# A change to a kernel

A Trainium2 kernel in Tile for eight cores. Each change is traced through the code before it is run; then its result is given, and at the end why.

## The inputs

From the reference program:

~~~python
D_MODEL = 1024
BATCH = 1
SEQ = 2048
DEPTH = 1
HEAD_DIM = 64
GLA_WIDTH = 3 * D_MODEL // 8
HGRN_WIDTH = 3 * D_MODEL // 8
MLSTM_WIDTH = D_MODEL - GLA_WIDTH - HGRN_WIDTH
GLA_HEADS = GLA_WIDTH // HEAD_DIM
GLA_DK = HEAD_DIM // 2
GLA_GATE_RANK = 16
GLA_GATE_TAU = 16.0
HGRN_HEADS = HGRN_WIDTH // HEAD_DIM
HGRN_DK = HEAD_DIM
MLSTM_HEADS = MLSTM_WIDTH // HEAD_DIM
MLSTM_CONV = 4
D_FF = 4 * D_MODEL
CHUNK = 64
EPS = 1e-6
IN_SPLITS = (GLA_HEADS * GLA_DK, GLA_HEADS * GLA_DK, GLA_WIDTH, GLA_GATE_RANK, GLA_WIDTH,
             HGRN_HEADS * HGRN_DK, HGRN_HEADS * HGRN_DK, HGRN_WIDTH, HGRN_WIDTH,
             2 * MLSTM_WIDTH, MLSTM_WIDTH, MLSTM_HEADS, MLSTM_HEADS, MLSTM_WIDTH)
D_IN = sum(IN_SPLITS)
IN_OFFSETS = tuple(int(o) for o in np.cumsum(IN_SPLITS)[:-1])
kernel_name = 'hybrid_gla_hgrn2_mlstm_adaln_trunk'
_first_inputs = setup_float32
_narrow_inputs = setup_float32
~~~

The reference program's inputs, by name, type and shape, before any split over the cores:

~~~text
x: bfloat16 [1, 2048, 1024]
c: bfloat16 [1, 1024]
w_ada: bfloat16 [1, 1024, 6144]
b_ada: bfloat16 [1, 6144]
norm_mix: bfloat16 [1, 1024]
norm_mlp: bfloat16 [1, 1024]
w_in: bfloat16 [1, 1024, 3736]
gla_w_gate: bfloat16 [1, 16, 192]
gla_b_gate: bfloat16 [1, 192]
gla_norm: bfloat16 [1, 64]
hgrn_lb_logits: bfloat16 [1, 384]
hgrn_norm: bfloat16 [1, 64]
mlstm_conv: bfloat16 [1, 4, 512]
mlstm_gate_b: bfloat16 [1, 8]
mlstm_norm: bfloat16 [1, 256]
w_out: bfloat16 [1, 1024, 1024]
w_ff1: bfloat16 [1, 1024, 4096]
w_ff2: bfloat16 [1, 4096, 1024]
final_norm: bfloat16 [1024]
~~~

## The kernel

This version passes the check below. Parts that the changes do not touch are left out, as marked.

~~~python
import ml_dtypes
import numpy as np
from concourse import bass, mybir
A = mybir.AluOpType
AF = mybir.ActivationFunctionType
AX = mybir.AxisListType
BF = mybir.dt.bfloat16
F32 = mybir.dt.float32
U16 = mybir.dt.uint16
NCORE = 8
T = 256
EPS = 1e-6
PAYW = 514
PIECES = ((0, 2), (64, 2), (128, 4), (160, 4), (192, 4), (224, 4))
BFN = ml_dtypes.bfloat16
def input_shard_spec():
    ax = ("core_a", "core_b", "hbm")
    return {"w_ada": (None, ax, None), "c": (None, ax)}
def _tables():
    p = np.arange(128)
    ident = np.eye(128, dtype=np.float32)
    ii = np.arange(32)[None, :]
    jj = (p % 32)[:, None]
    lv = [jj == ii]
    for l in range(5):
        B = 1 << l
# ... lines 27 to 50 left out
def kernel(tc, ins, outs):
    nc = tc.nc
    V, S, G, PE = nc.vector, nc.scalar, nc.gpsimd, nc.tensor
# ... lines 54 to 60 left out
    pairs_t = nc.inline_tensor(pairs_np)
    groups = [list(range(8))]
    def link(a, b, cls):
        tc.add_manual_dep(a.ins, b.ins.name, mybir.DependencyInfo(cls, mybir.DependencyReason.DATA), reason="order")
    def dep(a, b):
        link(a, b, mybir.DependencyClass.Sync)
    def order(a, b):
        link(a, b, mybir.DependencyClass.NoSync)
    phase = [None, []]
    def act(*a, **k):
        i = S.activation(*a, **k)
        if phase[0] is not None:
            order(i, phase[0])
        phase[1].append(i)
        return i
    def table(name):
        t = S.preload_act_table_set(name)
        for i in phase[1]:
            order(t, i)
        phase[0], phase[1] = t, []
    loads = []
    def wload(dst, src, after=None):
        i = nc.sync.dma_start(out=dst, in_=src)
        if len(loads) >= 3:
            dep(i, loads[-3])
        if after is not None:
            dep(i, after)
        loads.append(i)
        return i
    with tc.sbuf_pool(name="wts", bufs=10) as wp, tc.sbuf_pool(name="per", bufs=1) as per, \
            tc.psum_pool(name="psz", bufs=4) as pz, tc.psum_pool(name="pss", bufs=1) as pss:
        def zt(shape=(128, 512), dt=F32):
            return pz.tile(list(shape), dt, name="z", tag="z")
        def st(g, shape=(128, 2, 512), dt=F32):
            return pss.tile(list(shape), dt, name=f"sc{g}", tag=f"sc{g}")
        def wtile(cols):
            return wp.tile([128, 8, cols], BF, name="w", tag="w")
        cb = per.tile([128, 1], BF, name="cb")
        idb = per.tile([128, 128], BF, name="idb")
        R0 = per.tile([64, 128], BF, name="R0")
        R1 = per.tile([16, 128], BF, name="R1")
        big = per.tile([128, 324], BF, name="big")
        small = per.tile([4, 388], F32, name="small")
        negb = per.tile([68, 512], BF, name="negb")
        cm = per.tile([128, 24], F32, name="cm")
        wgp = per.tile([17, 6, 64], BF, name="wgp")
        gb0 = per.tile([4, 2], BF, name="gb0")
        wg = per.tile([128, 8, 96], BF, name="wg")
        xtm = per.tile([128, 2, 1024], BF, name="xtm")
        nc.sync.dma_start(out=cb[:], in_=ins["c"][0, :].rearrange("(p o) -> p o", o=1))
        S.dma_start(out=idb[:], in_=id_t[:, :])
        table("natural_log_exp_and_others")
        V.memset(wgp[:], 0.0)
        V.memset(wg[:], 0.0)
        ada1 = wtile(256)
        ada1f = ada1[:].rearrange("p k f -> p (k f)")
        nc.sync.dma_start(out=ada1f, in_=ins["w_ada"][0, :, 0:2048])
        pid = nc.sync.partition_id()
        early = tc.sbuf_pool(name="early", bufs=1)
        ep = early.__enter__()
        xh = ep.tile([3, 1024], BF, name="xh")
        xsrc = ins["x"][0, bass.ds(pid * T, T), :].rearrange("(a p) f -> p a f", p=128)
        nc.sync.dma_start(out=xtm[:, 0, :], in_=xsrc[:, 0, :])
        nc.sync.dma_start(out=xtm[:, 1, :], in_=xsrc[:, 1, :])
        prev = (pid + 7) % 8
        nc.sync.dma_start(out=xh[:], in_=ins["x"][0, :, :].rearrange("(c r) f -> c r f", r=T)[bass.ds(prev, 1), T - 3:T, :].rearrange("o r f -> (o r) f"))
        S.dma_start(out=R0[0:48, :], in_=ins["b_ada"][0, :].rearrange("(a f) -> a f", f=128))
        w_in = ins["w_in"][0, :, :].rearrange("(k p) f -> p k f", p=128)
        nc.sync.dma_start(out=R0[48:56, :], in_=ins["norm_mix"][0, :].rearrange("(a f) -> a f", f=128))
        nc.sync.dma_start(out=R0[56:64, :], in_=ins["norm_mlp"][0, :].rearrange("(a f) -> a f", f=128))
        onesb = per.tile([128, 128], BF, name="onesb")
        onesf = per.tile([128, 256], F32, name="onesf")
        epst = per.tile([128, 1], F32, name="epst")
        G.memset(onesb[:], 1.0)
        G.memset(onesf[:], 1.0)
        V.memset(epst[:], EPS)
        gl = per.tile([17, T], BF, name="gl")
        GT = per.tile([96, T], F32, name="GT")
        Lh = per.tile([68, T], BF, name="Lh")
        acc = [per.tile([128, 2, 6, 32], BF, name=f"acc{g}") for g in range(2)]
        V.memset(gl[:], 1.0)
        V.memset(GT[:], 0.0)
        V.memset(Lh[:], 0.0)
        for g in range(2):
            V.memset(acc[g][:], 0.0)
        ST = [per.tile([128, 2, 6, 128], BF, name=f"ST{g}") for g in range(2)]
        for g in range(2):
            G.memset(ST[g][:], 0.0)
        Q0 = per.tile([128, 3, T], BF, name="q0", tag="q0")
        K0 = per.tile([128, 3, T], BF, name="k0", tag="k0")
        sgc = per.tile([128, 1], F32, name="sgc")
        cond = per.tile([128, 1], BF, name="cond")
        V.tensor_scalar(sgc[:], cb[:], -80.0, None, A.max)
        sgc_i = act(sgc[:], sgc[:], AF.Exp, scale=-1.0)
        V.tensor_scalar(sgc[:], sgc[:], 1.0, None, A.add)
        V.reciprocal(sgc[:], sgc[:])
        cond_i = V.tensor_tensor(cond[:], cb[:], sgc[:], A.mult)
        for t in (Q0, K0):
            order(V.memset(t[:], 0.0), cond_i)
        def modpart(w, n, nm):
            p = zt()
            for u in range(n):
                mm_i = PE.matmul(p[:, u:u + 1], w[:, u * 128:(u + 1) * 128], cond[:], start=True, stop=True, skip_group_check=True)
            ml = per.tile([128, n], F32, name=nm + "l")
            mg = per.tile([128, 8, n], F32, name=nm + "g")
            fin = V.tensor_copy(ml[:], p[:, 0:n])
            with tc.collective(replica_groups=groups, shared_outs=[mg[:]], sems=1) as cc:
                (rs,) = cc.sems
                inc = cc.remote_dma_broadcast_einops(mg[:], ml[:], remote_sem=rs, repeat="R p f -> S p R f")
                cc.wait_inc(rs, inc, acquire=[mg[:]])
            return mg, fin, mm_i
        mg1, mod1, mod1m = modpart(ada1f, 16, "m1")
        def wcols(a, b, after=None):
            t = wtile(b - a)
            wload(t[:, 0:4, :], w_in[:, 0:4, a:b], after)
            wload(t[:, 4:8, :], w_in[:, 4:8, a:b], after)
            return t
        nc.sync.dma_start(out=R1[:], in_=ins["mlstm_conv"][0, :, :].rearrange("t (a f) -> (t a) f", f=128))
        w_gqk = wtile(384)
        wload(w_gqk[:, 0:4, :], w_in[:, 0:4, 0:384], mod1)
        nc.sync.dma_start(out=wg[:, :, 0:16], in_=w_in[:, :, 768:784])
        nc.sync.dma_start(out=wg[:, :, 32:36], in_=w_in[:, :, 3472:3476])
        nc.sync.dma_start(out=wg[:, :, 64:68], in_=w_in[:, :, 3476:3480])
        wload(w_gqk[:, 4:8, :], w_in[:, 4:8, 0:384])
        nc.sync.dma_start(out=wgp[0:16, :, 0:32], in_=ins["gla_w_gate"][0, :, :].rearrange("r (h f) -> r h f", f=32))
        nc.sync.dma_start(out=wgp[16:17, :, 0:32], in_=ins["gla_b_gate"][0:1, :].rearrange("o (h f) -> o h f", f=32))
        nc.sync.dma_start(out=gb0[:], in_=ins["mlstm_gate_b"][0, :].rearrange("(s h) -> h s", h=4))
        nc.sync.dma_start(out=big[:], in_=big_t[:, :])
        w_hf = wcols(1552, 1936)
        w_hq = wcols(1168, 1552)
        nc.sync.dma_start(out=small[:], in_=small_t[:, :])
        nc.sync.dma_start(out=negb[:], in_=neg_t[:, :])
        nc.sync.dma_start(out=cm[:], in_=core_t[bass.ds(pid, 1), :, :].rearrange("o p f -> (o p) f"))
        ada2 = wp.tile([128, 8, 512], BF, name="w", tag="w")
        ada2f = ada2[:].rearrange("p k f -> p (k f)")
        wload(ada2f[:, 0:2048], ins["w_ada"][0, :, 2048:4096])
        wload(ada2f[:, 2048:4096], ins["w_ada"][0, :, 4096:6144])
        w_mqk = wcols(2704, 3216)
        w_gv = wcols(384, 768)
        w_hi = wcols(1936, 2320)
        w_m = wcols(3216, 3736)
        w_gg = wcols(784, 1168)
        w_ho = wcols(2320, 2704)
        col0p = zt((128, 1024), BF)
        PE.transpose(col0p[:, 0:64], R0[:], idb[0:64, 0:64])
        col0 = per.tile([128, 64], F32, name="col0")
        V.tensor_copy(col0[:], col0p[:, 0:64])
        col1p = zt((128, 1024), BF)
        PE.transpose(col1p[:, 0:16], R1[:], idb[0:16, 0:16])
        col1 = per.tile([128, 16], F32, name="col1")
        col1_i = V.tensor_copy(col1[:], col1p[:, 0:16])
        c_conv = 0
        warm = st(1)
        for i in range(20):
            i = PE.matmul(warm[:, i % 2, 0:128], idb[:], idb[:], start=True, stop=True, skip_group_check=True)
            order(i, mod1m)
        W = 260
        hT = per.tile([128, 8, W], BF, name="hT", tag="hT")
        V.memset(hT[:, :, 0:1], 0.0)
        ssh = ep.tile([3, 1], F32, name="ssh")
        jk = ep.tile([128, 1024], BF, name="jk")
        jk2 = ep.tile([128, 1024], BF, name="jk2")
        jkh = ep.tile([3, 1024], BF, name="jkh")
        xs = ep.tile([128, 2, 1024], BF, name="xs")
        xhs = ep.tile([3, 1024], BF, name="xhs")
        xsum = [ep.tile([128, 2], F32, name=f"xsum{a}") for a in range(2)]
        for a in range(2):
            order(S.activation(jk[:, a * 512:a * 512 + 512], xtm[:, a, 0:512], AF.Square, accum_out=xsum[a][:, 0:1]), sgc_i)
            order(V.scalar_tensor_tensor(jk2[:, a * 512:a * 512 + 512], xtm[:, a, 512:1024], 1.0, xtm[:, a, 512:1024], A.mult, A.mult, accum_out=xsum[a][:, 1:2]), cond_i)
            V.tensor_tensor(xsum[a][:, 0:1], xsum[a][:, 0:1], xsum[a][:, 1:2], A.add)
        tpx = [zt((128, 4, 256), BF), st(0, (128, 4, 256), BF), zt((128, 4, 256), BF)]
        slot = [(0, 0), (0, 1), (0, 2), (0, 3), (1, 0), (2, 0), (2, 1), (2, 2)]
        for a in range(2):
            act(xsum[a][:, 0:1], xsum[a][:, 0:1], AF.Ln, scale=1.0 / 1024, bias=epst[:])
            xe_i = act(xsum[a][:, 0:1], xsum[a][:, 0:1], AF.Exp, scale=-0.5)
            V.tensor_scalar(xs[:, a, :], xtm[:, a, :], xsum[a][:, 0:1], None, A.mult)
            for k in range(8):
                PE.transpose(tpx[slot[k][0]][:, slot[k][1], a * 128:(a + 1) * 128], xs[:, a, k * 128:(k + 1) * 128], idb[:])
        mod1s = per.tile([128, 16], F32, name="mod1s")
        V.tensor_reduce(mod1s[:], mg1[:].rearrange("p r u -> p u r"), AX.X, A.add)
        V.tensor_tensor(mod1s[:], mod1s[:], col0[:, 0:16], A.add)
        sh1 = mod1s[:, 0:8]
        gs1 = per.tile([128, 8], F32, name="gs1")
        gs1_i = V.scalar_tensor_tensor(gs1[:], mod1s[:, 8:16], 1.0, col0[:, 48:56], A.add, A.mult)
        order(col1_i, gs1_i)
        for k in range(8):
            if k < 5:
                last_hT = V.tensor_scalar(hT[:, k, 4:260], tpx[slot[k][0]][:, slot[k][1], :], gs1[:, k:k + 1], sh1[:, k:k + 1], A.mult, A.add)
            else:
                S.activation(hT[:, k, 4:260], tpx[2][:, slot[k][1], :], AF.Identity, scale=gs1[:, k:k + 1], bias=sh1[:, k:k + 1])
        idf = per.tile([128, 128], F32, name="idf")
        V.tensor_copy(idf[:], idb[:])
        lvm = per.tile([128, 6, 32], U16, name="lvm")
        lv_i = V.tensor_copy(lvm[:], big[:, 0:192].rearrange("p (a b) -> p a b", b=32))
        caus = big[:, 192:320]
        oneh = per.tile([128, 4], F32, name="oneh")
        order(lv_i, last_hT)
        on_i = V.tensor_copy(oneh[:], big[:, 320:324])
        order(on_i, last_hT)
        order(S.activation(jkh[:], xh[:], AF.Square, accum_out=ssh[:]), xe_i)
        act(ssh[:], ssh[:], AF.Ln, scale=1.0 / 1024, bias=epst[0:3, :])
        act(ssh[:], ssh[:], AF.Exp, scale=-0.5)
# ... lines 263 to 266 left out
        hh0 = ep.tile([128, 8, 3], F32, name="hh0")
        V.tensor_tensor(hh0[:], tph[:, :, 0:3], gs1[:].unsqueeze(2).to_broadcast([128, 8, 3]), A.mult)
        V.tensor_tensor(hT[:, :, 1:4], hh0[:], sh1.unsqueeze(2).to_broadcast([128, 8, 3]), A.add)
        early.__exit__(None, None, None)
        mid = tc.sbuf_pool(name="mid", bufs=1, reuse_waits="tile")
        mp = mid.__enter__()
        Q = [Q0, mp.tile([128, 3, T], BF, name="q1", tag="q1")]
        K = [K0, mp.tile([128, 3, T], BF, name="k1", tag="k1")]
        F = [mp.tile([128, 3, T], F32, name=f"f{g}", tag=f"f{g}") for g in range(2)]
        Fb = [mp.tile([128, 3, T], BF, name=f"fb{g}", tag=f"fb{g}") for g in range(2)]
        S01 = [None, None]
        pay32 = mp.tile([128, PAYW // 2], F32, name="pay")
        scal = mp.tile([128, 16], F32, name="scal")
        gb = mp.tile([4, 2], F32, name="gb")
        V.tensor_copy(gb[:], gb0[:])
        V.memset(scal[:], 0.0)
        def perm(x):
            return x.rearrange("p (w c) -> p c w", c=8)
        def nat(x):
            return x.rearrange("p (c w) -> p c w", c=8)
        def zchan(ps, w, c0, m, n0=4, n=T, after=None):
            for k in range(8):
                i = PE.matmul(ps, w[:, k, c0:c0 + m], hT[:, k, n0:n0 + n], start=(k == 0), stop=(k == 7))
                if k == 0 and after is not None:
                    order(i, after)
            return i
        pg = zt()
        pg_i = zchan(pg[0:68, 0:T], wg, 0, 68)
        gl_i = S.activation(gl[0:16, :], pg[0:16, 0:T], AF.Copy)
        mi4 = mp.tile([4, T], F32, name="mi4", tag="mi4")
        mf4 = mp.tile([4, T], F32, name="mf4", tag="mf4")
        l4 = mp.tile([4, T], F32, name="l4", tag="l4")
        m4 = mp.tile([4, T], F32, name="m4", tag="m4")
        b4 = mp.tile([4, T], F32, name="b4", tag="b4")
        V.tensor_scalar(mf4[:], pg[64:68, 0:T], gb[:, 1:2], None, A.add)
        V.tensor_scalar(mi4[:], pg[32:36, 0:T], gb[:, 0:1], None, A.add)
        ga = mp.tile([128, 3, T], F32, name="ga", tag="ga")
        u = st(0)
        uf = u[:].rearrange("p b f -> p (b f)")
        for i in range(3):
            PE.matmul(uf[:, i * T:(i + 1) * T], wgp[:].rearrange("r h f -> r (h f)")[:, i * 128:(i + 1) * 128], gl[:], start=True, stop=True, skip_group_check=True)
        gaf = ga[:].rearrange("p t f -> p (t f)")
        def gqk(b, prev):
            p = zt()
            zchan(p[:, 0:T], w_gqk, b * 128, 128, after=pg_i)
            for j in range(4):
                c = b * 128 + j * 32
                h = c % 192 // 32
                src, r = p[j * 32:j * 32 + 32, 0:T], slice(h % 2 * 64, h % 2 * 64 + 32)
                dst = perm((Q if c < 192 else K)[0][r, h // 2, :])
                sc = 32.0 ** -0.5 if c < 192 else 1.0
                if b == 1:
                    i = S.activation(dst, nat(src), AF.Copy, scale=sc)
                else:
                    i = V.tensor_scalar(dst, nat(src), sc, None, A.mult)
                if prev is not None:
                    order(i, prev)
            return i
        gx = [S.activation(gaf, uf[:, 0:3 * T], AF.Abs)]
        q_i = gqk(0, None)
        gx.append(act(ga[:], ga[:], AF.Exp, scale=-1.0))
        gx.append(act(ga[:], ga[:], AF.Ln, bias=1.0))
        f_i = V.scalar_tensor_tensor(gaf, uf[:, 0:3 * T], 0.0, gaf, A.min, A.subtract)
        order(f_i, q_i)
        gx.append(gqk(1, gx[-1]))
        k_i = gqk(2, f_i)
        for x in (Fb, F):
            fexp = act(x[0][:].rearrange("p t (w c) -> p t c w", c=8), ga[:].rearrange("p t (c w) -> p t c w", c=8), AF.Exp, scale=1.0 / 16)
            order(fexp, gx[-1])
            gx.append(fexp)
        order(S.activation(l4[:], mf4[:], AF.Abs), fexp)
        act(l4[:], l4[:], AF.Exp, scale=-1.0)
        act(l4[:], l4[:], AF.Ln, bias=1.0)
        Tl, Tb, steps, tlast = {}, {}, {}, {}
        turn = [0]
        def st2():
            turn[0] ^= 1
            return st(turn[0])
        def blk(x, g, t, r, c):
            return perm(x[g][r, t, :])[:, c, :]
        def tchain(g):
            t32, tb = F[g], Fb[g]
            Tl[g], Tb[g] = [], []
            for l in range(8):
                Tl[g].append(t32)
                Tb[g].append(tb)
                n = 8 * (16 >> l) if l < 5 else T >> (l + 1)
                tn = mp.tile([128, 3, n], F32, name=f"T{g}{l}")
                if l < 5:
                    tv = t32[:].rearrange("p t (n s c) -> p (t n) s c", s=2, c=8)
                    tlast[g] = G.tensor_tensor(tn[:].rearrange("p t (n c) -> p (t n) c", c=8), tv[:, :, 0], tv[:, :, 1], A.mult)
                else:
                    tv = t32[:].rearrange("p t (n s) -> p (t n) s", s=2)
                    tlast[g] = G.tensor_tensor(tn[:].rearrange("p t n -> p (t n)"), tv[:, :, 0], tv[:, :, 1], A.mult)
                t32 = tn
                if l < 4:
                    tb = mp.tile([128, 3, n], BF, name=f"Tb{g}{l}")
                    S.activation(tb[:], tn[:], AF.Copy)
            Tl[g].append(t32)
        def unit32(g, lvl):
            u = st2()
            for t in range(3):
                for a in range(2):
                    for c in range(4):
                        for par in range(2):
                            r = slice(par * 64, par * 64 + 64)
                            x = (t * 2 + a) * 32
                            PE.matmul(u[c * 32:c * 32 + 32, par, x:x + 32], blk(K, g, t, r, a * 4 + c), blk(Q, g, t, r, a * 4 + c),
                                      start=True, stop=True, skip_group_check=True, tile_position=(par * 64, c * 32))
            return lambda: V.copy_predicated(acc[g][:], lvm[:, lvl:lvl + 1, :].unsqueeze(1).to_broadcast([128, 2, 6, 32]),
                                             u[:, :, 0:192].rearrange("p b (x i) -> p b x i", i=32))
        def advance(g, l):
            q, k, t32 = Q[g], K[g], Tl[g][l]
            B = 1 << l
            if l < 5:
                n = 16 // B
                v = lambda x: x[:].rearrange("p t (n s b c) -> p (t n) s b c", s=2, b=B, c=8)
                tb = Tb[g][l][:].rearrange("p t (n s c) -> p (t n) s c", s=2, c=8)
                sh = [128, 3 * n, B, 8]
                if l < 4:
                    V.tensor_tensor(v(q)[:, :, 1], v(q)[:, :, 1], tb[:, :, 0].unsqueeze(2).to_broadcast(sh), A.mult)
                    steps[g, l] = V.tensor_tensor(v(k)[:, :, 0], v(k)[:, :, 0], tb[:, :, 1].unsqueeze(2).to_broadcast(sh), A.mult)
                else:
                    qn = mp.tile([128, 3, T], BF, name=f"qn{g}")
                    kn = mp.tile([128, 3, T], BF, name=f"kn{g}")
                    w = lambda x: x[:].rearrange("p t (c s b) -> p t s b c", s=2, b=16)
                    V.tensor_tensor(w(qn)[:, :, 1], v(q)[:, :, 1], tb[:, :, 0].unsqueeze(2).to_broadcast(sh), A.mult)
                    steps[g, l] = V.tensor_tensor(w(kn)[:, :, 0], v(k)[:, :, 0], tb[:, :, 1].unsqueeze(2).to_broadcast(sh), A.mult)
                    S.activation(w(qn)[:, :, 0], v(q)[:, :, 0], AF.Copy)
                    S.activation(w(kn)[:, :, 1], v(k)[:, :, 1], AF.Copy)
                    Q[g], K[g] = qn, kn
            else:
                sh = [128, 3 * (T // (2 * B)), B]
                v = lambda x: x[:].rearrange("p t (n s b) -> p (t n) s b", s=2, b=B)
                tv = t32[:].rearrange("p t (n s) -> p (t n) s", s=2)
                V.tensor_tensor(v(q)[:, :, 1], v(q)[:, :, 1], tv[:, :, 0:1].to_broadcast(sh), A.mult)
                steps[g, l] = V.tensor_tensor(v(k)[:, :, 0], v(k)[:, :, 0], tv[:, :, 1:2].to_broadcast(sh), A.mult)
        def tree(g, room):
            fin = unit32(g, 0)
            fill(room)
            V.tensor_tensor(Q[g][:], Q[g][:], Fb[g][:], A.mult)
            fin()
            yield
            for l in range(8):
                if l < 5:
                    fin = unit32(g, l + 1)
                elif l == 5:
                    u = st2()
                    for t in range(3):
                        for a in range(2):
                            for c in range(2):
                                for par in range(2):
                                    r = slice(par * 64, par * 64 + 64)
                                    x = (t * 2 + a) * 32
                                    PE.matmul(u[c * 64:c * 64 + 32, par, x:x + 32], K[g][r, t, a * 128 + c * 64:a * 128 + c * 64 + 32], Q[g][r, t, a * 128 + c * 64 + 32:a * 128 + c * 64 + 64],
                                              start=True, stop=True, skip_group_check=True, tile_position=(par * 64, c * 64))
                    def fin(u=u):
                        for c in range(2):
                            S.activation(ST[g][c * 64:c * 64 + 32, :, :, c * 64 + 32:c * 64 + 64],
                                         u[c * 64:c * 64 + 32, :, 0:192].rearrange("p b (x i) -> p b x i", i=32), AF.Copy)
                        for c in range(4):
                            r = slice(c * 32, c * 32 + 32)
                            G.tensor_copy(ST[g][r, :, :, c * 32:c * 32 + 32], acc[g][r])
                elif l == 6:
                    u = st2()
                    for t in range(3):
                        for a in range(2):
                            for par in range(2):
                                r = slice(par * 64, par * 64 + 64)
                                x = (t * 2 + a) * 64
                                PE.matmul(u[0:64, par, x:x + 64], K[g][r, t, a * 128:a * 128 + 64], Q[g][r, t, a * 128 + 64:a * 128 + 128],
                                          start=True, stop=True, skip_group_check=True, tile_position=(par * 64, 0))
                    def fin(u=u):
                        S.activation(ST[g][0:64, :, :, 64:128], u[0:64, :, 0:384].rearrange("p b (x i) -> p b x i", i=64), AF.Copy)
                else:
# ... lines 442 to 447 left out
                    def fin(u=u):
                        S01[g] = mp.tile([128, 2, 3, 128], BF, name=f"S01{g}", tag=f"fb{g}")
                        S.activation(S01[g][:], u[:, :, 0:384].rearrange("p b (t i) -> p b t i", i=128), AF.Copy)
                if l < 7:
                    fill(room)
                advance(g, l)
                fin()
                yield
        tchain(0)
        hf = []
        for i in range(6):
            if i % 2 == 0:
                bank = zt()
            hf.append(bank[:, i % 2 * T:i % 2 * T + T])
            if i < 3:
                zchan(hf[i], w_hf, i * 128, 128)
        table("sigmoid_and_others")
        sg = mp.tile([128, 3, T], BF, name="sg", tag="sg")
        zq = mp.tile([128, 4, W], BF, name="zq", tag="zq")
        vt = mp.tile([128, 2, 768], BF, name="vt")
        vm = mp.tile([128, 2, 4, 65], BF, name="vm")
        gate = mp.tile([128, 2, 1024], BF, name="gate")
        V.memset(vm[:, :, :, 64:65], 1.0)
        qkm = mp.tile([128, 4, T], BF, name="qkm")
        sgm = mp.tile([128, 4, T], BF, name="sgm", tag="sgm")
        cdg = per.tile([128, 16, 128], BF, name="cdg", tag="cdg")
# ... lines 474 to 481 left out
        lend = mp.tile([128, 4], F32, name="lend")
        colT = mp.tile([128, 2, 96], F32, name="colT")
        wk = mp.tile([128, 2, 4], F32, name="wk")
        gsc = mp.tile([128, 8, 16], F32, name="gsc")
        mod2s = per.tile([128, 32], F32, name="mod2s")
        gs2 = per.tile([128, 8], F32, name="gs2")
        g1, sh2, sc2, g2 = [mod2s[:, i * 8:(i + 1) * 8] for i in range(4)]
        box = {}
        def zchang(ps, w, c0, m, n0=4, n=T):
            for k in range(8):
                PE.matmul(ps, w[:, k, c0:c0 + m], hT[:, k, n0:n0 + n], start=(k == 0), stop=(k == 7))
                yield 1
        def ztokg(us, a, parts):
            for k in range(8):
                for u, (w, c0, n) in zip(us, parts):
                    PE.matmul(u[:, 0:n], hT[:, k, 4 + a * 128:132 + a * 128], w[:, k, c0:c0 + n], start=(k == 0), stop=(k == 7))
                    yield n / 256
        def ztok(a, parts):
            us = [zt() for _ in parts]
            for _ in ztokg(us, a, parts):
                pass
            return us
        def kt_t(g):
            kt = (mp if g else per).tile([128, 2, 384], BF, name=f"kt{g}", tag=f"q{g}")
            tp = zt((128, 1024), BF)
            for a in range(2):
                for t in range(3):
                    PE.transpose(tp[:, (a * 3 + t) * 128:(a * 3 + t + 1) * 128], K[g][:, t, a * 128:(a + 1) * 128], idb[:])
            S.activation(kt[:].rearrange("p a f -> p (a f)"), tp[:, 0:768], AF.Copy)
            return kt
        def endstate(g, kt):
            up = zt()
            for t in range(3):
                for a in range(2):
                    PE.matmul(up[:, t * 128:t * 128 + 128], kt[:, a, t * 128:(t + 1) * 128],
                              vt[:, a, g * 384 + t * 128:g * 384 + (t + 1) * 128], start=(a == 0), stop=(a == 1), skip_group_check=True)
            for par in range(2):
                r = slice(par * 64, par * 64 + 64)
                V.tensor_copy(payu[r, g], up[r, 0:384].rearrange("p (t v) -> p t v", v=128)[:, :, par * 64:par * 64 + 64])
        def mlstm_scan():
            order(V.tensor_tensor_scan(b4[:], onesf[0:4, :], m4[:], 0.0, A.mult, A.add), list(steps.values())[-1])
            g4 = GT[0:4, :]
            G.tensor_tensor(g4, mi4[:], b4[:], A.subtract)
            G.tensor_copy(GT[64:68, :], b4[:])
        def mlstm_max():
            L4 = mp.tile([4, T], F32, name="L4", tag="mf4")
            order(V.tensor_tensor_scan(L4[:], onesf[0:4, :], GT[0:4, :], -1e30, A.mult, A.max), list(steps.values())[-1])
            G.tensor_copy(GT[32:36, :], L4[:])
            last = mp.tile([4, 2], F32, name="last")
            V.tensor_copy(last[:, 0:1], L4[:, 255:256])
            V.tensor_copy(last[:, 1:2], b4[:, 255:256])
            ldg = mp.tile([4, 4], F32, name="ldg")
            V.tensor_scalar(ldg[:], id4, last[:, 0:1], None, A.mult)
            box["last"], box["ldg"], box["L4"] = last, ldg, L4
        def mlstm_cols():
            last, ldg, L4 = box["last"], box["ldg"], box["L4"]
            p = zt()
            for i in range(2):
                PE.matmul(p[:, 2 * i:2 * i + 2], sel[:, i, :], last[:], start=True, stop=True, skip_group_check=True)
            PE.matmul(p[:, 4:8], one4, ldg[:], start=True, stop=True, skip_group_check=True)
            for a in range(2):
                PE.transpose(p[:, 16 + a * 96:16 + (a + 1) * 96], GT[:, a * 128:(a + 1) * 128], idf[0:96, 0:96])
            V.tensor_copy(scal[:, 6:10], p[:, 0:4])
            V.tensor_copy(lend[:], p[:, 4:8])
            V.tensor_copy(colT[:].rearrange("p a f -> p (a f)"), p[:, 16:208])
            V.tensor_tensor(wk[:], colT[:, :, 0:4], lend[:].unsqueeze(1).to_broadcast([128, 2, 4]), A.subtract)
            for g in range(2):
                G.tensor_copy(scal[:, g * 3:g * 3 + 3], Tl[g][8][:, :, 0])
            with tc.collective(replica_groups=groups, shared_outs=[gsc[:]], sems=1) as cc:
                (rs,) = cc.sems
                inc = cc.remote_dma_broadcast_einops(gsc[:], scal[:], remote_sem=rs, repeat="R p f -> S p R f")
                cc.wait_inc(rs, inc, acquire=[gsc[:]])
            r1 = mp.tile([4, T], F32, name="r1", tag="l4")
            h1 = mp.tile([4, T], BF, name="h1")
            G.tensor_copy(Lh[0:4, :], L4[:])
            G.tensor_tensor(r1[:], L4[:], Lh[0:4, :], A.subtract)
            G.tensor_copy(h1[:], r1[:])
            G.tensor_copy(Lh[32:36, :], h1[:])
            G.tensor_tensor(r1[:], r1[:], h1[:], A.subtract)
            G.tensor_copy(Lh[64:68, :], r1[:])
        def mod2():
            V.tensor_reduce(mod2s[:], box["mg2"][:].rearrange("p r u -> p u r"), AX.X, A.add)
            V.tensor_tensor(mod2s[:], mod2s[:], col0[:, 16:48], A.add)
            V.scalar_tensor_tensor(gs2[:], sc2, 1.0, col0[:, 56:64], A.add, A.mult)
        def between():
            yield from zchang(hf[3], w_hq, 0, 128)
            for i in range(3):
                act(perm(F[1][:, i, :]), nat(hf[i]), AF.Sigmoid)
                act(perm(K[1][:, i, :]), nat(hf[i]), AF.Sigmoid, scale=-1.0)
            order(G.tensor_scalar(m4[:], mf4[:], 0.0, None, A.min), tlast[0])
            G.tensor_tensor(m4[:], m4[:], l4[:], A.subtract)
            act(sg[:, 0, :], hf[3], AF.Sigmoid)
            for i in range(1, 3):
                yield from zchang(hf[3 + i], w_hq, i * 128, 128)
            for i in range(1, 3):
                act(sg[:, i, :], hf[3 + i], AF.Sigmoid)
            for i in range(3):
                V.tensor_tensor(perm(Q[1][:, i, :]), nat(hf[3 + i]), nat(sg[:, i, :]), A.mult)
            tchain(1)
            G.tensor_copy(Fb[1][:], F[1][:])
            box["mg2"] = modpart(ada2f, 32, "m2")[0]
            yield 4
            for i in range(4):
                p = zt()
                yield from zchang(p[:, 0:W], w_mqk, i * 128, 128, 0, W)
                S.activation(zq[:, i, :], p[:, 0:W], AF.Copy)
            V.tensor_scalar(zq[:, :, 0:4], zq[:, :, 0:4], cm[:, 0:1], None, A.mult)
            mlstm_scan()
            mlstm_max()
            for a in range(2):
                us = [zt(), zt()]
                yield from ztokg(us, a, [(w_gv, 0, 384), (w_hi, 0, 384)])
                for b in range(2):
                    S.activation(vt[:, a, b * 384:b * 384 + 384], us[b][:, 0:384], AF.Copy)
                if a == 0:
                    yield 0
                    mlstm_cols()
            mod2()
            for i in range(4):
                p = zt()
                for tap in range(4):
                    PE.matmul(p[:, 0:T], cdg[:, tap * 4 + i, :], zq[:, i, 1 + tap:1 + tap + T], start=(tap == 0), stop=(tap == 3))
                    yield 1
                act(sgm[:, i, :], p[:, 0:T], AF.Sigmoid)
                if i < 2:
                    V.tensor_tensor(qkm[:, i, :], p[:, 0:T], sgm[:, i, :], A.mult)
                else:
                    V.scalar_tensor_tensor(qkm[:, i, :], p[:, 0:T], 0.125, sgm[:, i, :], A.mult, A.mult)
            kt0 = kt_t(0)
            yield 3
            table("natural_log_exp_and_others")
            act(wk[:], wk[:], AF.Exp)
            us = [zt()]
            yield from ztokg(us, 0, [(w_m, 0, 256)])
            S.activation(vm[:, 0, :, 0:64], us[0][:, 0:256].rearrange("p (h f) -> p h f", f=64), AF.Copy)
            endstate(0, kt0)
            yield 4
            us = [zt()]
            yield from ztokg(us, 1, [(w_m, 0, 256)])
            S.activation(vm[:, 1, :, 0:64], us[0][:, 0:256].rearrange("p (h f) -> p h f", f=64), AF.Copy)
            tp = zt((128, 1024), BF)
            for a in range(2):
                for i in range(2):
                    PE.transpose(tp[:, a * 256 + i * 128:a * 256 + i * 128 + 128], qkm[:, 2 + i, a * 128:(a + 1) * 128], idb[:])
            ktm = mp.tile([128, 2, 256], BF, name="ktm")
            V.tensor_tensor(ktm[:].rearrange("p a (h f) -> p (a h) f", f=64), tp[:, 0:512].rearrange("p (x f) -> p x f", f=64),
                            wk[:].rearrange("p a h -> p (a h)").unsqueeze(2).to_broadcast([128, 8, 64]), A.mult)
            yield 6
            p = zt()
            for i in range(2):
                for a in range(2):
                    PE.matmul(p[:, i * 130:(i + 1) * 130], ktm[:, a, i * 128:(i + 1) * 128],
                              vm[:, a, 2 * i:2 * i + 2, :].rearrange("p h f -> p (h f)"), start=(a == 0), stop=(a == 1), skip_group_check=True)
            for par in range(2):
                r = slice(par * 64, par * 64 + 64)
                S.activation(paym[r], p[r, 0:260].rearrange("p (i f) -> p i f", f=130)[:, :, par * 65:par * 65 + 65], AF.Copy)
        filler = between()
        def fill(room):
            while room > 0:
                c = next(filler, None)
                if c is None:
                    return
                room -= c
        t0, t1 = tree(0, 6), tree(1, 8)
        for _ in range(6):
            next(t0)
        for _ in range(3):
            next(t1)
            next(t0)
        for _ in t1:
            pass
        fill(1e9)
        endstate(1, kt_t(1))
        def rowbc(vec, dst, gd, after=None):
            gd_i = G.tensor_tensor(gd[:], idb[:].unsqueeze(1).to_broadcast([128, 8, 128]), vec.unsqueeze(2).to_broadcast([128, 8, 128]), A.mult)
            if after is not None:
                order(gd_i, after)
            for h in range(2):
                u = st(0)[:, 0, :]
                for k in range(4):
                    PE.matmul(u[:, k * 128:k * 128 + 128], onesb[:], gd[:, h * 4 + k, :], start=True, stop=True, skip_group_check=True)
                S.activation(dst[:, h * 512:(h + 1) * 512], u, AF.Copy)
        g1b = per.tile([128, 1024], BF, name="g1b", tag="g1b")
        g2b = per.tile([128, 1024], BF, name="g2b")
        gath32 = mp.tile([128, 8, PAYW // 2], F32, name="gath")
# ... lines 667 to 671 left out
        rowbc(g1, g1b, mp.tile([128, 8, 128], BF, name="gd", tag="mixT"), tlast[1])
# ... lines 673 to 685 left out
        Ac = mp.tile([128, 3, 12, 6], F32, name="Ac")
        bt = mp.tile([128, 3, 12, 2], F32, name="bt")
# ... lines 688 to 690 left out
        first = V.tensor_tensor(Ac[:, 0, 0:8], gf[:, :, 0:6], mm.to_broadcast([128, 8, 6]), A.mult)
        order(first, steps[1, 7])
        second = V.tensor_tensor(bt[:, 0, 0:8], gl2[:, :, :, 1], mm.to_broadcast([128, 8, 2]), A.mult)
        order(second, first)
        V.tensor_tensor(Ac[:, 0, 0:8], Ac[:, 0, 0:8], mi_.to_broadcast([128, 8, 6]), A.add)
        for s in range(2):
# ... lines 697 to 699 left out
        er = mp.tile([128, 8, 2], F32, name="er")
        tot = mp.tile([128, 2], F32, name="tot")
        Min = mp.tile([128, 2], F32, name="Min")
        V.tensor_tensor(er[:], bt[:, 2, 0:8], bt[:, 2, 4:12], A.add)
        Wb = mp.tile([128, 7, 6], BF, name="Wb")
        suf = mp.tile([128, 7, 6], F32, name="suf")
# ... lines 706 to 715 left out
        r4 = mp.tile([128, 2, 2], F32, name="r4")
# ... lines 717 to 719 left out
        Mr = mp.tile([128, 4], F32, name="Mr")
        V.tensor_copy(Mr[:], p[:, 0:4])
        Mb = Mr[:].unsqueeze(1).to_broadcast([128, 2, 4])
        Gt = mp.tile([128, 2, 4], F32, name="Gt")
        s12 = mp.tile([128, 3, 2, 4], F32, name="s12")
# ... lines 725 to 730 left out
        Wm = mp.tile([128, 4, 384], BF, name="Wm")
# ... lines 732 to 741 left out
        Pm = mp.tile([128, 4, 384], BF, name="Pm", tag="ga")
# ... lines 743 to 749 left out
        gain = mp.tile([128, 1024], BF, name="gain", tag="sgm")
# ... lines 751 to 754 left out
        def gates_z(a):
            sge[a] = per.tile([128, 1024], F32, name="sge", tag="cdg")
            u = ztok(a, [(w_gg, 0, 384), (w_ho, 0, 384)])
            guz[a] = u[0]
            u += ztok(a, [(w_m, 264, 256)])
            return [act(sge[a][:, i * 384:i * 384 + n], u[i][:, 0:n], AF.Exp, scale=-1.0) for i, n in ((0, 384), (1, 384), (2, 256))]
        def gates_f(a, eng):
            e = sge[a]
            eng.tensor_scalar(e[:], e[:], 1e18, None, A.min)
            l = act(e[:], e[:], AF.Ln, bias=1.0)
            s = act(gate[:, a, :], e[:], AF.Exp, scale=-1.0)
            m = V.tensor_tensor(gate[:, a, 0:384], guz[a][:, 0:384], gate[:, a, 0:384], A.mult)
            return [l, s], [m, eng.tensor_tensor(gate[:, a, :], gate[:, a, :], gain[:], A.mult)]
# ... lines 768 to 778 left out
        for c in range(8):
            t = wp.tile([128, 4, 1024], BF, name="w", tag="w")
# ... lines 781 to 801 left out
        SB = mp.tile([128, 6, 128], BF, name="SB", tag="sg")
        CB = mp.tile([128, 2, 130], BF, name="CB")
        G.memset(SB[:], 0.0)
        G.memset(CB[:], 0.0)
        tU = mp.tile([128, 7, 64, 6], BF, name="tU")
# ... lines 807 to 809 left out
        tM = mp.tile([128, 7, 2, 65], BF, name="tM")
# ... lines 811 to 822 left out
        mixT = mp.tile([128, 8, T], BF, name="mixT", tag="mixT")
        x2p = [per.tile([128, 1024 // ng], BF, name=f"x2p{n}") for n, (t0, ng) in enumerate(PIECES)]
        x2n = per.tile([128, 2, 1024], BF, name="x2n", tag="cdg")
# ... lines 826 to 834 left out
        for i in g0m:
            order(i, tU_i)
        line, aline = [tU_i], []
        def dve(i):
            order(i, line[-1])
            line.append(i)
        def sc(i):
            if aline:
                order(i, aline[-1])
            aline.append(i)
        for a in range(2):
            y[a] = mp.tile([128, 1024], BF, name="y", tag=f"f{a}")
            sqo[a] = (mp if a else per).tile([128, 2, 384], BF, name="sqo", tag=f"k{a}")
            rr[a] = mp.tile([128, 16], F32, name=f"rr{a}")
            hm[a] = mp.tile([128, 4, 65], F32, name="hm", tag=("mi4", "m4")[a])
            hi_[a] = mp.tile([128, 4, 65], F32, name="hi", tag=("b4", "l4")[a])
            dn[a] = mp.tile([128, 4], F32, name=f"dn{a}")
            mu[a] = mp.tile([128, 4], F32, name=f"mu{a}")
            hc[a] = mp.tile([128, 4, 64], F32, name=f"hc{a}")
            sqm[a] = mp.tile([128, 4, 64], BF, name=f"sqm{a}")
            sc(act(sqo[a][:], os_[a][:, :, 0:384], AF.Square))
            dve(V.tensor_tensor(hm[a][:], om0s[a][:, 0:260].rearrange("p (h f) -> p h f", f=65), s12[:, 0, a, :].unsqueeze(2).to_broadcast([128, 4, 65]), A.mult))
        def inter(a):
            dve(V.tensor_tensor(hi_[a][:], om1s[a][:, 0:260].rearrange("p (h f) -> p h f", f=65), s12[:, 1, a, :].unsqueeze(2).to_broadcast([128, 4, 65]), A.mult))
            G.tensor_tensor(hm[a][:], hm[a][:], hi_[a][:], A.add)
        def sums(a):
            dve(V.tensor_reduce(rr[a][:, 0:12], sqo[a][:].rearrange("p g (h f) -> p (g h) f", f=64), AX.X, A.add))
            sc(act(rr[a][:, 0:12], rr[a][:, 0:12], AF.Ln, scale=1.0 / 64, bias=epst[:]))
            sc(act(rr[a][:, 0:12], rr[a][:, 0:12], AF.Exp, scale=-0.5))
        def means(a):
            dve(V.tensor_reduce(mu[a][:], hm[a][:, :, 0:64], AX.X, A.add))
            G.tensor_scalar(mu[a][:], mu[a][:], 1.0 / 64, None, A.mult)
            G.tensor_tensor(hc[a][:], hm[a][:, :, 0:64], mu[a][:].unsqueeze(2).to_broadcast([128, 4, 64]), A.subtract)
            sc(act(sqm[a][:], hc[a][:], AF.Square))
        def tmix(a, h):
            tp = st(a, (128, 4, 128), BF)
            for k in range(4):
                PE.transpose(tp[:, k, :], y[a][:, (h * 4 + k) * 128:(h * 4 + k + 1) * 128], idb[:])
            sc(S.activation(mixT[:, h * 4:h * 4 + 4, a * 128:(a + 1) * 128], tp[:], AF.Copy))
        def scaled(a):
            dve(V.tensor_tensor(y[a][:, 0:768].rearrange("p (g h f) -> p g h f", g=2, f=64), os_[a][:, :, 0:384].rearrange("p g (h f) -> p g h f", f=64),
                                rr[a][:, 0:12].rearrange("p (g h) -> p g h", g=2).unsqueeze(3).to_broadcast([128, 2, 6, 64]), A.mult))
            dve(V.tensor_tensor(y[a][:, 0:768], y[a][:, 0:768], gate[:, a, 0:768], A.mult))
            tmix(a, 0)
        def denom(a):
            dve(V.scalar_tensor_tensor(dn[a][:], hm[a][:, :, 64], -1.0, hm[a][:, :, 64], A.mult, A.max))
            dve(V.tensor_tensor(dn[a][:], dn[a][:], s12[:, 2, a, :], A.max))
            dve(V.reciprocal(dn[a][:], dn[a][:]))
        def var(a):
            rm = rr[a][:, 12:16]
            dve(V.tensor_reduce(rm, sqm[a][:], AX.X, A.add))
            dve(V.tensor_tensor(rm, rm, dn[a][:], A.mult))
            dve(V.tensor_tensor(rm, rm, dn[a][:], A.mult))
            sc(act(rm, rm, AF.Ln, scale=1.0 / 64, bias=epst[:]))
            sc(act(rm, rm, AF.Exp, scale=-0.5))
        def lnorm(a):
            rm = rr[a][:, 12:16]
            dve(V.tensor_tensor(rm, rm, dn[a][:], A.mult))
            dve(V.tensor_tensor(y[a][:, 768:1024].rearrange("p (h f) -> p h f", f=64), hc[a][:], rm.unsqueeze(2).to_broadcast([128, 4, 64]), A.mult))
            dve(V.tensor_tensor(y[a][:, 768:1024], y[a][:, 768:1024], gate[:, a, 768:1024], A.mult))
            tmix(a, 1)
        us = [None, None]
        hT2 = per.tile([128, 8, T], BF, name="hT2", tag="hT")
        def project(a, ks):
            if us[a] is None:
                us[a] = [zt(), zt()]
                for hf in range(2):
                    PE.matmul(us[a][hf][:], idb[:], xtm[:, a, hf * 512:(hf + 1) * 512], start=True, stop=False)
            for hf in range(2):
                for k in ks:
                    PE.matmul(us[a][hf][:], mixT[:, k, a * 128:(a + 1) * 128], wo[hf][:, k, :], start=False, stop=(k == 7))
        def norm2(a):
            u = us[a]
            ss2 = per.tile([128, 2], F32, name=f"ss2{a}")
            jk3 = per.tile([128, 2, 512], BF, name="jk3", tag="g1b")
# ... lines 910 to 918 left out
        def modulate(a):
            c = slice(a * 128, (a + 1) * 128)
            for k in range(4):
                dve(V.tensor_scalar(hT2[:, k, c], tp2[0][:, k, c], gs2[:, k:k + 1], sh2[:, k:k + 1], A.mult, A.add))
                last = act(hT2[:, k + 4, c], tp2[1][:, k, c], AF.Identity, scale=gs2[:, k + 4:k + 5], bias=sh2[:, k + 4:k + 5])
            return last
        def keep(a, after):
            for n, (t0, ng) in enumerate(PIECES):
                if t0 // 128 == a:
                    nt, w = 128 // ng, 1024 // ng
                    for q in range(ng):
                        hf, c0 = q * w // 512, q * w % 512
                        src, dst = us[a][hf][t0 % 128:t0 % 128 + nt, c0:c0 + w], x2p[n][q * nt:(q + 1) * nt, :]
                        if hf == 0:
                            dve(V.tensor_copy(dst, src))
                        else:
                            order(act(dst, src, AF.Copy), after)
        inter(0)
        inter(1)
# ... lines 938 to 965 left out
        aT = lp.tile([128, 32, T], BF, name="aT")
        def ff1(m0, nb, c0, c1):
            u = zt()
            n = c1 - c0
            for s in range(nb):
                m = m0 + s
                for k in range(8):
                    PE.matmul(u[:, s * n:(s + 1) * n], f1[m // 4][:, k, (m % 4) * 128:(m % 4) * 128 + 128], hT2[:, k, c0:c1], start=(k == 0), stop=(k == 7), skip_group_check=True)
            fv = lp.tile([128, 512], BF, name="fv", bufs=3)
            S.activation(fv[:], u[:], AF.Relu)
            fvv = fv[:].rearrange("p (a t) -> p a t", t=n)
            V.tensor_tensor(aT[:, m0:m0 + nb, c0:c1], fvv, fvv, A.mult)
        NH = 2
# ... lines 979 to 987 left out
        for m in range(NH * 4, 32, 2):
            ff1(m, 2, 0, T)
            if m == 16:
                rowbc(g2, g2b, lp.tile([128, 8, 128], BF, name="gd2"))
        pair = {}
        for ng in sorted({ng for _, ng in PIECES}):
            nt, w = 128 // ng, 1024 // ng
            fnp = lp.tile([128, w], BF, name=f"fnp{ng}")
            g2p = lp.tile([128, w], BF, name=f"g2p{ng}")
# ... lines 997 to 1000 left out
            pr = lp.tile([128, 128], F32, name=f"pair{ng}")
            nc.sync.dma_start(out=pr[:], in_=pairs_t[ng // 2 - 1, :, :])
            pair[ng] = (fnp, g2p, pr)
        def send(dst, src):
            with tc.collective(replica_groups=groups, shared_outs=[dst], sems=1) as cc:
                (rs,) = cc.sems
                inc = cc.remote_dma_broadcast_einops(dst, src, remote_sem=rs, repeat="R p f -> S p R f")
                cc.wait_inc(rs, inc, acquire=[dst])
        orows = out[0, :, :].rearrange("(r q) f -> q r f", q=T)
        def finish_piece(n, x3p, sp):
# ... lines 1011 to 1015 left out
            rp = lp.tile([128, 1], F32, name="rp", bufs=2)
            act(rp[:], pp[:, 0, 0:1], AF.Ln, scale=1.0 / 1024, bias=epst[:])
            act(rp[:], rp[:], AF.Exp, scale=-0.5)
            yp = lp.tile([128, w], BF, name=f"yp{ng}", bufs=2)
            V.scalar_tensor_tensor(yp[:], x3p[:], rp[:], fnp[:], A.mult, A.mult)
            gp = lp.tile([128, 8, w], BF, name=f"gp{n}")
# ... lines 1022 to 1025 left out
        for n, (t0, ng) in enumerate(PIECES):
# ... lines 1027 to 1035 left out
            x3p = lp.tile([128, w], F32, name=f"x3p{ng}", bufs=2)
            jkp = lp.tile([128, w], BF, name=f"jkp{ng}", bufs=2)
            sp = lp.tile([128, 1], F32, name="sp", bufs=2)
# ... lines 1039 to 1045 left out
~~~

## The check

Each version is built for the chip and then run in the instruction-level simulator with its race detector on. The run must end, and the outputs must be finite and agree with the reference within bounds. A version can fail by a data race, a semaphore race, a deadlock, NaN or inf, wrong values, a read of memory that it has not written, or a refusal by the build. The simulator fills memory that was never written with NaN and refuses most reads of bytes that still belong to an earlier tile. Tile gives a tile its slot at its first write; tiles of one tag take their slots in the order in which the code first writes them, while other ready work may be reordered; a deadlock over slots is found when the kernel is built. The race detector takes semaphore waits and drains, with what follows from them, as order. Queue order serves between TensorE's matmuls and transposes, except in the row-tile case below; on another engine it does not order a compute instruction's write after an earlier compute instruction's read, whatever the distance. It also counts as data races, when nothing orders them, two engines on one PSUM bank and 32-partition quadrant, reads included; two matmuls from different row tiles of one tiling mode into one bank and quadrant; and two Pool instructions in which different Q7 cores both read or both write the same 16 partitions, the cores being counted from each operand's start partition. A wait on an engine's compute instruction covers its earlier compute instructions. Most reads of SBUF or PSUM bytes last written under another tensor's name are refused, padding included.

## Change 1, to the kernel above

~~~diff
--- before.py
+++ after.py
@@ -157,6 +157,7 @@
         cond_i = V.tensor_tensor(cond[:], cb[:], sgc[:], A.mult)
         for t in (Q0, K0):
             order(V.memset(t[:], 0.0), cond_i)
+        steps = {}
         def modpart(w, n, nm):
             p = zt()
             for u in range(n):
@@ -164,6 +165,8 @@
             ml = per.tile([128, n], F32, name=nm + "l")
             mg = per.tile([128, 8, n], F32, name=nm + "g")
             fin = V.tensor_copy(ml[:], p[:, 0:n])
+            if steps:
+                order(fin, list(steps.values())[-1])
             with tc.collective(replica_groups=groups, shared_outs=[mg[:]], sems=1) as cc:
                 (rs,) = cc.sems
                 inc = cc.remote_dma_broadcast_einops(mg[:], ml[:], remote_sem=rs, repeat="R p f -> S p R f")
@@ -337,7 +340,7 @@
         order(S.activation(l4[:], mf4[:], AF.Abs), fexp)
         act(l4[:], l4[:], AF.Exp, scale=-1.0)
         act(l4[:], l4[:], AF.Ln, bias=1.0)
-        Tl, Tb, steps, tlast = {}, {}, {}, {}
+        Tl, Tb, tlast = {}, {}, {}
         turn = [0]
         def st2():
             turn[0] ^= 1
@@ -575,16 +578,15 @@
                 yield from zchang(hf[3 + i], w_hq, i * 128, 128)
             for i in range(1, 3):
                 act(sg[:, i, :], hf[3 + i], AF.Sigmoid)
-            for i in range(3):
-                V.tensor_tensor(perm(Q[1][:, i, :]), nat(hf[3 + i]), nat(sg[:, i, :]), A.mult)
             tchain(1)
             G.tensor_copy(Fb[1][:], F[1][:])
             box["mg2"] = modpart(ada2f, 32, "m2")[0]
-            yield 4
             for i in range(4):
                 p = zt()
                 yield from zchang(p[:, 0:W], w_mqk, i * 128, 128, 0, W)
                 S.activation(zq[:, i, :], p[:, 0:W], AF.Copy)
+                for x in (range(3) if i == 0 else ()):
+                    order(V.tensor_tensor(perm(Q[1][:, x, :]), nat(hf[3 + x]), nat(sg[:, x, :]), A.mult), list(steps.values())[-1])
             V.tensor_scalar(zq[:, :, 0:4], zq[:, :, 0:4], cm[:, 0:1], None, A.mult)
             mlstm_scan()
             mlstm_max()
~~~

### Trace

1. Hunks in order.
 - Hunk 1 creates `steps = {}` before `modpart`.
 - Hunk 2 makes `fin` (VectorE copy, PSUM tag `z` to `ml`) NoSync-ordered behind the newest entry of `steps`, if there is one.
 - Hunk 3 drops `steps` from the later tuple assignment.
 - Hunk 4 moves the three `Q[1]` products (readers of `hf[3..5]` in PSUM and of `sg`, writers of tag `q1`) behind the first `w_mqk` block, orders them behind a step, and removes `yield 4`.
 No shape or pool size changes.

2. Names. Does any function see a different `steps`? `advance`, `modpart`, `mlstm_scan`, `mlstm_max` and `between` all close over the one kernel-level name, and the tuple is now `Tl, Tb, tlast = {}, {}, {}` with three values. At `m1` the dict is empty, so `if steps:` skips the edge. Closed.

3. Filler by hand: `fill` subtracts each yielded value. `t0` has room 6 on its first six `next` calls (initial, l=0..4). `zchang` for `hf[3]`, `hf[4]`, `hf[5]` yields 24 ones, so fills 1 to 4 use exactly 24. Fill 5 (l=3) resumes: `sg` activations, `tchain(1)`, the `Fb[1]` copy, `modpart`, then six matmuls of `w_mqk` block 0. Fill 6 (l=4) issues matmuls 7 and 8, resumes to the `zq` copy and the three products, then four matmuls of block 1.

4. Is `Q[1]` written in code before `unit32(1, 0)` reads it? The products come in the sixth `next(t0)`, and the first `next(t1)` follows that loop. `Q[1]` still names tile `q1`; `Q[g], K[g] = qn, kn` for g=1 comes only at its l=4. Each product covers all 256 columns of its x, and x runs 0 to 2, so every byte is written under that name. Closed.

5. Is `list(steps.values())[-1]` ever taken from an empty dict? In fill 5, `advance(0, 2)` has run, so `fin` gets step (0,2). In fill 6, `advance(0, 3)` has run, so the products get (0,3). Both are VectorE instructions already written in the code, so the edges point backward on one queue.

6. PSUM slots, tag `z`, four: A holds `hf[0]`, `hf[1]`; B holds `hf[2]`, `hf[3]`; C holds `hf[4]`, `hf[5]`. `modpart` takes the fourth, D. Block 0 of `w_mqk` is a fifth tile while B and C are still unread by the products. Does it starve? A's readers are the sigmoid activations of `hf[0]` and `hf[1]`, written right after `zchang(hf[3])`, so A frees. Block 1 is first written after the products; B, C or D can then supply its slot, and all their readers precede it. No slot waits on a later instruction.

7. Can the edge on `fin` close a loop? Step (0,2) needs `Tb[0][2]` from `tchain(0)`, the `K[0]`/`Q[0]` chain, and earlier PE reads. None needs D, `mg2` or a later Pool instruction. The collective after `fin` starts later, on every core alike, and `mod2` reads `mg2` further down. No cycle appears.

8. Bank conflicts: the products read B and C after their matmuls, which precede them in the code; block 0 writes A's bank. ScalarE reads C for `sg` and produces the product's second operand, so that dependency orders it before the product. The Trainium skill's PSUM page makes reads against reads in a bank collide; between ScalarE on `hf[4]`, `hf[5]` and VectorE on `hf[3]`, in B, the banks differ. ScalarE's earlier reads in B (`hf[2]`, and `hf[3]` for `sg`) share a tile with the product, which Tile serializes by bank. Each product has one PSUM input, so it is legal.

9. Removing `yield 4` pulls later filler forward. Does `kt_t(0)` now read `K[0]` before `advance(0, 7)`? Before `kt_t(0)` there are 24 + 32 + 24 + 24 + 16 = 120 units. By the ninth `next(t0)`, fills total 8×6 + 3×8 = 72, plus small overshoots. Far from 120.

10. `mlstm_scan` lands in the l=0 fill of `t1`: the initial `t1` fill finishes block 1 and half of block 2, `t0` l=5 takes six more, and that fill takes the last six of block 3. The last step is (0,5), already written. `mlstm_cols` needs `Tl[1][8]`, made in fill 5. The sigmoid activations still precede the `natural_log_exp_and_others` load. Holds.

11. Tags: `q1` is next taken by `kt1`, after all of `t1`; `sg` next by `SB`, long after. Reuse order is unchanged.

12. No fault was found. The riskiest new access is the late read of `hf[3..5]` with five `z` tiles in play; A's sigmoid readers written earlier close it, and the sixth fill places the products before `next(t1)`. The forecast is a pass.

Verdict before the run: it passes the check (chance of passing: 91 in 100).

### Result

The version passed the check.

## Why change 1 passed

A near version read memory that it had not written, or went out of bounds:

~~~text
concourse.bass_interp.WorkerFailure: Worker process crashed during simulation: 1 (exit code 1), 2 (exit code 1), 3 (exit code 1), 4 (exit code 1), 5 (exit code 1), 6 (exit code 1), 7 (exit code 1), 8 (exit code 1)
Worker 1 raised RuntimeError: Attempt to read data for sbuf tensor q1_349 (id: 63) accessed memory that's potentially conflicting with
- xh_136 (line 121, id: 19)
(The other workers' errors are in this exception's `raised`, and on stderr.)
~~~

From that version to this one:

~~~diff
--- before.py
+++ after.py
@@ -582,10 +582,9 @@
             G.tensor_copy(Fb[1][:], F[1][:])
             box["mg2"] = modpart(ada2f, 32, "m2")[0]
-            yield 4
             for i in range(4):
                 p = zt()
                 yield from zchang(p[:, 0:W], w_mqk, i * 128, 128, 0, W)
                 S.activation(zq[:, i, :], p[:, 0:W], AF.Copy)
-                for x in ((0,), (1, 2), (), ())[i]:
+                for x in (range(3) if i == 0 else ()):
                     order(V.tensor_tensor(perm(Q[1][:, x, :]), nat(hf[3 + x]), nat(sg[:, x, :]), A.mult), list(steps.values())[-1])
             V.tensor_scalar(zq[:, :, 0:4], zq[:, :, 0:4], cm[:, 0:1], None, A.mult)
~~~

The easiest place to break is the first read of `Q[1]`. `unit32(1, 0)` runs at the first `next(t1)`, before that call's `fill(room)`, so all three products must be written within the six `next(t0)` calls. By the code, those give six fills of 6. Four fills consume the 24 yields of the three `w_hq` products. Without `yield 4`, the fifth issues six matmuls of the first `w_mqk` block. The sixth issues the last two, resumes past the `zq` copy, runs `range(3) if i == 0`, and then issues four matmuls of the next block.

In the near version `yield 4` leaves the fifth fill two matmuls. The sixth takes the other six and stops at the block's eighth yield, before any product. Its message names exactly this tile: a read of `q1_349` meets bytes of `xh_136`, an `early` tile whose pool was already closed. The reader is likely `unit32(1, 0)`; the message names no instruction.

Both differing lines matter. With `yield 4` gone but the split `((0,), (1, 2), (), ())` kept, x = 1 and 2 would still come too late (by the count, not run). The rule that deciding bytes must be written before they are read comes from the stated check and the message.

On a chip. No chip run of this version is shown, and a pass in the simulator leaves that open.

The trace in hindsight. No conclusion is found false, but the reason that step 8 gives for C is too narrow: the product of x = 1 reads `hf[4]` and takes only `sg[:, 1, :]`, so its operand does not order it behind the sigmoid that reads `hf[5]` in the same bank; as step 8 says for B, it is Tile's serializing of one tile's bank that does. Steps 3 and 4 decided it: the fill count places the three products in the sixth fill, ahead of `unit32(1, 0)`. Recounts agree: 24 units before `tchain(1)`, 120 before `kt_t(0)` against 72 plus overshoot at the ninth `next(t0)`, and (0,5) as the last step when `mlstm_scan` is written. Step 6 left open which slot serves the second `w_mqk` block; the pass shows that no slot deadlock arose in the build, and that the step edges of steps 5 and 7 close no cycle. The near version's failure confirms that the placement counted in step 3 is what matters.

To carry over. When writes move inside a generator that a filler drains by yield counts, count the units up to the first reader outside it, and check that the generator is resumed past the last write, not merely up to the yield before it.
